# A change to a kernel

A Trainium2 kernel in raw Bass. Each change is traced through the code before it is run; then its result is given, and at the end why.

## The inputs

From the reference program:

~~~python
D_MODEL = 1024
BATCH = 1
SEQ = 256
DEPTH = 2
HEAD_DIM = 64
D_MIX = D_MODEL
SSM_WIDTH = D_MIX // 4
SSM_CH = 16
SSM_GROUPS = SSM_WIDTH // SSM_CH
SSM_STATE = 64
ATTN_HEADS = (D_MIX - SSM_WIDTH) // (2 * HEAD_DIM)
MLA_HEADS = ATTN_HEADS
MLA_NOPE = HEAD_DIM
MLA_ROPE = HEAD_DIM // 2
MLA_V = HEAD_DIM
MLA_Q_RANK = 192
MLA_KV_RANK = 128
NSA_HEADS = ATTN_HEADS
NSA_KV_HEADS = 2
NSA_REP = NSA_HEADS // NSA_KV_HEADS
NSA_DIM = HEAD_DIM
CMP_BLOCK = 32
CMP_STRIDE = 16
SEL_BLOCK = 64
SEL_TOPN = 8
WINDOW = 256
REL_BUCKETS = 32
REL_MAX_DIST = 128
XATTN_HEADS = 4
XATTN_DIM = D_MODEL // XATTN_HEADS
MEM_TOKENS = 256
FF_DENSE = 2816
N_EXPERTS = 8
TOP_K = 2
FF_EXPERT = 3584
Q_BLOCK = 128
ROPE_THETA = 10000.0
EPS = 1e-6
NEG_INF = -1e30
FORCE = 1e9
N_DENSE = (DEPTH + 1) // 2
N_MOE = DEPTH // 2
MLA_WIDTH = MLA_HEADS * MLA_V
NSA_WIDTH = NSA_HEADS * NSA_DIM
IN_COLS = sum(IN_SPLITS)
kernel_name = "hymba_s5_mla_nsa_moe_trunk"
~~~

The reference program's inputs, by name, type and shape:

~~~text
x: float32 [1, 256, 1024]
mem: float32 [1, 256, 1024]
w_in: float32 [2, 1024, 1778]
w_out: float32 [2, 1024, 1024]
mix_norm: float32 [2, 1024]
out_norm: float32 [2, 1024]
ssm_a_re: float32 [2, 16, 64]
ssm_a_im: float32 [2, 16, 64]
ssm_b_re: float32 [2, 16, 64, 16]
ssm_b_im: float32 [2, 16, 64, 16]
ssm_c_re: float32 [2, 16, 16, 64]
ssm_c_im: float32 [2, 16, 16, 64]
ssm_d: float32 [2, 256]
ssm_log_dt: float32 [2, 16]
ssm_w_glu: float32 [2, 256, 256]
mla_q_norm: float32 [2, 192]
mla_w_uq: float32 [2, 192, 576]
mla_kv_norm: float32 [2, 128]
mla_w_ukv: float32 [2, 128, 768]
nsa_cmp_pe: float32 [2, 2, 32, 64]
nsa_cmp_w1: float32 [2, 2, 2048, 64]
nsa_cmp_w2: float32 [2, 2, 64, 64]
rel_bias: float32 [32, 6]
xattn_norm: float32 [2, 1024]
mem_norm: float32 [2, 1024]
xattn_wq: float32 [2, 1024, 1024]
xattn_wkv: float32 [2, 1024, 2048]
xattn_wo: float32 [2, 1024, 1024]
ffn_norm: float32 [2, 1024]
dense_w_gate: float32 [1, 1024, 2816]
dense_w_up: float32 [1, 1024, 2816]
dense_w_down: float32 [1, 2816, 1024]
moe_router: float32 [1, 1024, 8]
moe_w_gate: float32 [1, 8, 1024, 3584]
moe_w_up: float32 [1, 8, 1024, 3584]
moe_w_down: float32 [1, 8, 3584, 1024]
final_norm: float32 [1024]
~~~

## The kernel

This version passes the check below. Parts that the changes do not touch are left out, as marked.

~~~python
import math
from contextlib import ExitStack
import concourse.bass as bass
from concourse import mybir
import numpy as np
ALU = mybir.AluOpType
ACT = mybir.ActivationFunctionType
AX = mybir.AxisListType
F32 = mybir.dt.float32
F32R = mybir.dt.float32r
U32 = mybir.dt.uint32
I32 = mybir.dt.int32
P = 128
D = 1024
KD = D // P
T = 256
TT = T // P
# ... lines 18 to 26 left out
FD, FE = 2816, 3584
NE = 8
PIECE = 256
DENSE_PIECES, MOE_PIECES = FD // PIECE, FE // PIECE
# ... lines 31 to 33 left out
RING = 6
SLOT = 2048
COMMON = 27
DENSE_CHUNKS = 3 * DENSE_PIECES
MOE_CHUNKS = 3 * MOE_PIECES
LAYER_CHUNKS = COMMON + DENSE_CHUNKS
assert LAYER_CHUNKS % RING == 0 and MOE_CHUNKS % RING == 0
CHUNKS = LAYER_CHUNKS + COMMON + NE * MOE_CHUNKS
MOE_FIRST = LAYER_CHUNKS + COMMON
# ... lines 43 to 49 left out
C_MIX, C_OUT, C_XN, C_MEM, C_FFN = 0, 8, 16, 24, 32
# ... lines 51 to 130 left out
NAMES = [j[0] for j in JOBS]
assert len(set(NAMES)) == len(NAMES)
# ... lines 133 to 143 stand in the diff
    def __getitem__(self, name):
        return self.sems[name]
    def at(self, name, n):
        return self.turn * MOE_COUNTS[name] + n
def trunk(nc, x, mem, weights, lparams, consts, onehot, relb, fgain, out, scratch, biasline, routed, expert_out, mem_cols):
    with ExitStack() as ctx:
# ... lines 150 to 153 left out
        def over(name, shape, of, at=0):
            return nc.alloc_sbuf_tensor_at(name, shape, F32R, offset=place[of] + 4 * at)
        def sem(name):
            return ctx.enter_context(nc.semaphore(name))
        ring = sb("ring", [P, RING, SLOT])
        attn = sb("attn", [P, 3 * SLOT])
        h = sb("h", [P, TT, D])
        row = sb("row", [P, TT, D])
# ... lines 162 to 195 left out
        upper = over("upper", [P, 3, SLOT], "attn")
        lower = over("lower", [P, RING, SLOT], "ring")
# ... lines 198 to 210 left out
        flag = sb("flag", [1, 1], I32)
# ... lines 212 to 217 left out
        ident = cs("ident")
# ... lines 219 to 221 left out
        half = cs("half")
# ... lines 223 to 237 left out
        bigf = big[:, :, :, :].rearrange("p a b n -> p (a b n)")
# ... lines 239 to 259 left out
        ss = small[:, 0:8]
        rstd = small[:, 8:16]
# ... lines 262 to 272 left out
        ssh = small[:, 436:440]
# ... lines 274 to 278 left out
        banks = [ctx.enter_context(nc.psum_tensor(f"bank{i}", [P, 512], F32)) for i in range(8)]
        ob = [banks[5], banks[6]]
        yb = banks[7]
        landed = [sem(f"landed{i}") for i in range(RING)]
        weights_used = sem("weights_used")
# ... lines 284 to 287 left out
        cols_landed = sem("cols_landed")
        lp_landed = sem("lp_landed")
# ... lines 290 to 295 stand in the diff
        mem_kept = sem("mem_kept")
        mem_back = sem("mem_back")
# ... lines 298 to 347 left out
        route_pe = sem("route_pe")
        flag_ready = sem("flag_ready")
# ... lines 350 to 356 stand in the diff
        zeroed = sem("zeroed")
        def index(name):
# ... lines 359 to 369 left out
        def wait_tile(eng, l, name):
# ... lines 371 to 373 left out
            else:
                eng.wait_ge(weights_used, l * LAYER_CHUNKS + RING + c + 1)
# ... lines 376 to 380 left out
        def f32(ap):
            return ap.bitcast(F32)
# ... lines 383 to 392 left out
        def layer_chunk_upper(act, l, c):
            act.wait_ge(landed[c % RING], 16 * (LAYER_CHUNKS // RING * l + c // RING + 1))
            if c >= 2:
                before = c - 1 if c == MEM_FIRST else c - 2
                act.wait_ge(weights_used, l * LAYER_CHUNKS + RING + before + 1)
            elif l:
                act.wait_ge(weights_used, RING + LAYER_CHUNKS - 2 + c)
            act.activation(upper_slot(c), ring[:, c % RING, :], ACT.Copy).then_inc(wt_upper[l], 1)
        def layer_chunk_lower(dve, l, c):
            dve.wait_ge(wt_upper[l], c + 1)
            dve.tensor_tensor(lower[:, c % RING, :], ring[:, c % RING, :], f32(upper_slot(c)), ALU.subtract).then_inc(wt_split[l], 1)
        hr = bigf[:, 0:1024].rearrange("p (b t n) -> p b t n", b=2, t=TT)
        gs = bigf[:, 2048:3072].rearrange("p (b t n) -> p b t n", b=2, t=TT)
        def third(q):
            return (q + 2) % 3
        def upper_part(act, land, first, c, turns, used, base, done):
            q = first + c
            act.wait_ge(land[q % RING], 16 * (q // RING + 1 + turns))
            if base is not None:
                act.wait_ge(used, base)
            act.activation(upper[:, third(q), :], ring[:, q % RING, :], ACT.Copy).then_inc(done, 1)
# ... lines 414 to 417 left out
        def dense_pe(pe, last_rows, last_columns):
            f0 = COMMON
            def part(i, half, n):
# ... lines 421 to 445 left out
            def down(i, n, start=False, between=None):
# ... lines 447 to 459 left out
                ins.then_inc(weights_used, 1)
            def step(i, n, start=False, between=None):
                part(i + 1, 0, n + 1)
                turn(i, n)
                part(i + 1, 1, n + 1)
                down(i, n, start, between=between)
# ... lines 466 to 476 left out
            def last_down():
# ... lines 478 to 481 left out
                for nn in range(2):
                    for t in range(TT):
# ... lines 484 to 488 left out
                        ins.then_inc(weights_used if (nn, t) == (1, TT - 1) else dense_done, 1)
            return last_down
        lg = bigf[:, 3072:3088].rearrange("p (t e) -> p t e", t=TT)
        sel = bigf[:, 3088:3104].rearrange("p (t e) -> p t e", t=TT)
        comb = bigf[:, 3104:3120].rearrange("p (t e) -> p t e", t=TT)
        rank = bigf[:, 3120:3136].rearrange("p (t e) -> p t e", t=TT)
# ... lines 495 to 501 left out
        before = cs("before")
        ones = cs("ones")
        def route_on_pe(pe, last_rows, last_columns):
# ... lines 505 to 512 left out
            ins.then_inc(route_pe, 1)
            pe.wait_ge(route, 1)
            pe.matmul(banks[6][:, 0:16], before, sel16, start=True, stop=False, skip_group_check=True)
# ... lines 516 to 521 stand in the diff
        slot8 = bigf[:, 3200:3216].rearrange("p (t e) -> p t e", t=TT)
        over8 = bigf[:, 3216:3232].rearrange("p (t e) -> p t e", t=TT)
        base8 = bigf[:, 3232:3240]
        choice = bigf[:, 3264:3296].rearrange("p (t c e) -> p t c e", t=TT, c=2)
        picked = bigf[:, 3296:3328].rearrange("p (t c e) -> p t c e", t=TT, c=2)
        pos4 = bigf[:, 3328:3332]
        over4 = bigf[:, 3332:3336]
        src4 = bigf[:, 3336:3340]
        oh = xvf[:, 0:256].rearrange("p (t j) -> p t j", t=TT)
# ... lines 531 to 536 stand in the diff
                return upper[:, third(first + c), :], lower[:, (first + c) % RING, :]
            def part(i, half, buf, count):
                up, lo = operands(3 * i - 1 + half, count)
                for k in range(4):
                    w = slice(k * 512, (k + 1) * 512)
                    kk = 4 * half + k
                    ins = split_product(pe, banks[i % 2][:, :], xeu[buf][:, kk, :], xel[buf][:, kk, :], up[:, w], lo[:, w],
                                        half == 0 and k == 0, half == 1 and k == 3)
                ins.then_inc(used, 1)
            def turn(i, g):
# ... lines 547 to 549 left out
                ins.then_inc(m["htr"], 1)
            def down(i, g, start=False, stop=False, final=False, between=None):
                up, lo = operands(3 * i + 2 if final else 3 * i + 4, 3 * g + (3 if final else 5))
                pe.wait_ge(m["ht"], m.at("ht", g + 1))
# ... lines 554 to 561 left out
                ins.then_inc(used, 1)
            def gather_first():
                pe.wait_ge(row_ready[1], 4)
                pe.wait_ge(m["onehot"], m.at("onehot", 1))
                for k in range(KD):
# ... lines 567 to 569 left out
                    if k == KD // 2 - 1:
                        ins.then_inc(m["half"], 1)
                ins.then_inc(m["gathered"], 1)
            def turn_rows(e, buf, loads):
                pe.wait_ge(m[f"rows{buf}"], m.at(f"rows{buf}", 16 * loads))
                pe.wait_ge(m["xe"], m.at("xe", e))
                for k in range(KD):
                    ins = pe.transpose(banks[5 + k // 4][:, (k % 4) * P:(k % 4 + 1) * P], xr[:, buf, k * P:(k + 1) * P], ident)
                ins.then_inc(m["gathered"], 1)
            def turn_onehot():
                pe.wait_ge(m["onehot"], m.at("onehot", 2))
                for t in range(TT):
# ... lines 582 to 594 stand in the diff
                turn(i, g)
                part(i + 1, 1, after, 3 * g + 4)
                if start:
                    pe.wait_ge(m["y"], m.at("y", e + 1))
                down(i, g, start, stop, between=between)
            def expert(e, buf, loads=None):
                step(0, e, 0, buf, buf, start=True)
                step(1, e, 1, buf, buf)
                with pe.Fori(1, N // 2 - 1) as r:
# ... lines 604 to 609 left out
                if loads is not None:
                    step(0, e, N - 2, buf, buf)
                    pe.wait_ge(m["xe"], m.at("xe", e + 2))
# ... lines 613 to 617 left out
            for half in range(2):
                if half == 0:
                    pe.wait_ge(m["xe_half"], m.at("xe_half", 1))
                else:
                    pe.wait_ge(m["xe"], m.at("xe", 1))
                pe.wait_ge(m["split"], m.at("split", half + 1))
                up, lo = upper[:, third(first + half), :], lower[:, (first + half) % RING, :]
                for k in range(4):
                    w = slice(k * 512, (k + 1) * 512)
                    kk = 4 * half + k
                    ins = split_product(pe, banks[0][:, :], xeu[0][:, kk, :], xel[0][:, kk, :], up[:, w], lo[:, w],
                                        half == 0 and k == 0, half == 1 and k == 3)
                ins.then_inc(used, 1)
            with pe.Fori(0, NE // 2 - 1) as pair:
                expert(2 * pair, 0, pair + 1)
                expert(2 * pair + 1, 1, pair + 1)
# ... lines 634 to 640 stand in the diff
                if first and c == 0:
                    wait_tile(act, 0, "xp3")
                upper_part(act, landed, COMMON, c, r, weights_used,
                           (None if c == 0 else RING + COMMON) if first else RING + COMMON + c - 2 + 6 * r, upper_done)
            def silu(i, n):
                if isinstance(n, int) and n == 0:
                    act.wait_ge(rstd_ready[0], 5)
                for t in range(TT):
                    if t == 0:
                        act.wait_ge(gu_done, n + 1)
                    else:
                        act.wait_ge(weights_used, RING + COMMON + (2 if isinstance(n, int) and n == 0 else 3 * n + 1))
                    if not (isinstance(n, int) and n == 0):
                        act.wait_ge(hid_done, TT * (n - 1) + t + 1)
                    act.activation(gs[:, i % 2, t, :], banks[5 + t][:, 0:256], ACT.Silu,
                                   scale=rstd[:, t:t + 1]).then_inc(silu_done, 1)
            def copy_units(i, n):
                act.wait_ge(hT_tr, n + 1)
                if not (isinstance(n, int) and n < 2):
                    act.wait_ge(weights_used, RING + COMMON + 3 * n - 1)
                act.activation(htu[:, i % 2, :], banks[7][:, :], ACT.Copy).then_inc(units_upper, 1)
            def step(i, n, r=0, chunks=3):
                copy_units(i, n)
                up(3 * i + 5, r)
                silu(i + 1, n + 1)
                for c in range(1, chunks):
                    up(3 * i + 5 + c, r)
# ... lines 668 to 678 left out
            with act.Fori(1, e) as r:
# ... lines 680 to 683 left out
            next_trigonometry()
            step(1, 2 * e + 1, e)
# ... lines 686 to 692 stand in the diff
                           (None if c == 0 else base) if isinstance(e, int) and isinstance(r, int) and e == 0 and c < 3 else free,
                           m["upper"])
            def silu(i, g):
                act.wait_ge(used, base + (2 if isinstance(g, int) and g == 0 else 3 * g + 1))
                act.activation(gs[:, i % 2, 0, :], banks[i % 2][:, 0:256], ACT.Silu).then_inc(m["silu"], 1)
            def copy_units(i, g):
                act.wait_ge(m["htr"], m.at("htr", g + 1))
                act.activation(htu[:, i % 2, 0:256], banks[2][:, 0:256], ACT.Copy).then_inc(m["ht_up"], 1)
            def copy_onehot():
                act.wait_ge(m["oh_t"], m.at("oh_t", 1))
                act.activation(ohT, banks[7][:, 0:256], ACT.Copy).then_inc(m["oh"], 1)
            def gathered(e, buf):
                first_rows = isinstance(e, int) and e == 0
                if first_rows:
                    act.wait_ge(m["half"], m.at("half", 1))
                for k in range(KD):
                    if k == (KD // 2 if first_rows else 0):
                        act.wait_ge(m["gathered"], m.at("gathered", e + 1))
                    act.activation(xeu[buf][:, k, :], banks[5 + k // 4][:, (k % 4) * P:(k % 4 + 1) * P], ACT.Copy,
                                   scale=cols[:, C_FFN + k:C_FFN + k + 1]).then_inc(m["xe_up"], 1)
# ... lines 713 to 721 stand in the diff
                copy_units(i, g)
                up(c, e, r)
                silu(i + 1, g + 1)
                for j in range(1, chunks):
                    up(c + j, e, r)
            def expert(e, buf, more=True):
                step(0, e, 0)
                step(1, e, 1)
                with act.Fori(1, N // 2 - 1) as r:
                    step(0, e, 2 * r, r)
                    step(1, e, 2 * r + 1, r)
                if more:
                    gathered(e + 1, 1 - buf)
                    step(0, e, N - 2, c=3 * (N - 2) + 5)
                    step(1, e, N - 1, c=3 * (N - 1) + 5)
                    expert_rows(e, MOE_CHUNKS * e + 3 * N + 2)
                else:
# ... lines 739 to 744 stand in the diff
                wait_tile(act, 1, "xp3")
            else:
                act.wait_ge(used, base)
            up(0, 0)
            up(1, 0)
            features()
# ... lines 751 to 760 left out
        def dense_dve(dve, last_half, next_angles):
            def low(c, n=0):
                lower_part(dve, COMMON, c, upper_done, c + 1 + n, split_done)
            def product(i, n):
                for t in range(TT):
                    dve.wait_ge(silu_done, TT * n + t + 1)
                    if t == 0 and not (isinstance(n, int) and n < 2):
                        dve.wait_ge(hT_tr, n - 1)
                    dve.scalar_tensor_tensor(hr[:, i % 2, t, :], banks[5 + t][:, 256:512], rstd[:, t:t + 1], gs[:, i % 2, t, :],
                                             ALU.mult, ALU.mult).then_inc(hid_done, 1)
            def units(i, n):
                dve.wait_ge(units_upper, n + 1)
                dve.tensor_tensor(htl[:, i % 2, :], banks[7][:, :], f32(htu[:, i % 2, :]), ALU.subtract).then_inc(hT_done, 1)
            def step(i, n, r=0, chunks=3):
                units(i, n)
                low(3 * i + 5, 6 * r)
                product(i + 1, n + 1)
                for c in range(1, chunks):
                    low(3 * i + 5 + c, 6 * r)
# ... lines 780 to 798 left out
            for n in range(2):
                for t in range(TT):
                    if (n, t) == (1, TT - 1):
                        dve.wait_ge(weights_used, RING + LAYER_CHUNKS)
                    else:
                        dve.wait_ge(dense_done, 2 * n + t + 1)
                    hs = h[:, t, n * 512:(n + 1) * 512]
                    dve.tensor_tensor(hs, hs, banks[2 * t + n][:, :], ALU.add).then_inc(ffn_added, 1)
        def router_on_dve(dve):
            n = [0]
            def link(ins):
                n[0] += 1
                ins.then_inc(ar1, 1)
                dve.wait_ge(ar1, n[0])
# ... lines 813 to 816 left out
            def choose():
# ... lines 818 to 829 left out
                dve.tensor_tensor(sel, comb, oh1, ALU.add).then_inc(route, 1)
                dve.wait_ge(route_pe, 2)
                link(dve.tensor_copy(rank, banks[6][:, 0:16].rearrange("p (t e) -> p t e", t=TT)))
            def differences():
                dve.wait_ge(rstd_ready[1], 5)
                link(dve.tensor_tensor(wd[:, 0:2], top[:, :, 1], top[:, :, 0], ALU.subtract))
                dve.tensor_tensor(wd[:, 0:2], wd[:, 0:2], rstd[:, 0:2], ALU.mult).then_inc(route, 1)
# ... lines 837 to 839 left out
                dve.tensor_scalar(flag[0:1, 0:1], eight[0:1, 10:11], float(P) + 0.5, None, ALU.is_gt).then_inc(flag_ready, 1)
            def shares():
                dve.wait_ge(flag_ready, 1)
# ... lines 843 to 850 left out
        def moe_dve(dve, m, tile, first, choose, differences, shares):
            places = cs("iota")[:, tile * P:(tile + 1) * P]
# ... lines 853 to 856 left out
            def gathered(e, buf):
                for k in range(KD):
# ... lines 859 to 862 left out
                    if k == KD // 2 - 1 and isinstance(e, int) and e == 0:
                        ins.then_inc(m["xe_half"], 1)
                ins.then_inc(m["xe"], 1)
            def low(c, e, n=0):
                lower_part(dve, first, c, m["upper"], m.at("upper", MOE_CHUNKS * e + c + 1 + n), m["split"])
            def product(i, g):
                dve.wait_ge(m["silu"], m.at("silu", g + 1))
                dve.tensor_tensor(hr[:, i % 2, 0, :], gs[:, i % 2, 0, :], banks[i % 2][:, 256:512], ALU.mult).then_inc(m["hid"], 1)
            def units(i, g):
                dve.wait_ge(m["ht_up"], m.at("ht_up", g + 1))
                dve.tensor_tensor(htl[:, i % 2, 0:256], banks[2][:, 0:256], f32(htu[:, i % 2, 0:256]),
                                  ALU.subtract).then_inc(m["ht"], 1)
            def step(i, e, n, r=0, c=None, chunks=3):
                c = 3 * i + 5 if c is None else c
                g = N * e + n
                units(i, g)
                low(c, e, 6 * r)
                product(i + 1, g + 1)
# ... lines 881 to 892 stand in the diff
                with dve.Fori(1, N // 2 - 1) as r:
                    step(0, e, 2 * r, r)
                    step(1, e, 2 * r + 1, r)
                gathered(e + 1, 1 - buf)
                step(0, e, N - 2, c=3 * (N - 2) + 5)
                step(1, e, N - 1, c=3 * (N - 1) + 5)
# ... lines 899 to 921 stand in the diff
            differences()
            low(1, 0)
# ... lines 924 to 927 left out
            product(0, 0)
            low(4, 0)
            with dve.Fori(0, NE // 2 - 1) as pair:
                expert(2 * pair, 0)
# ... lines 932 to 939 stand in the diff
            def link(ins):
                n[0] += 1
                ins.then_inc(m["index"], 1)
                pool.wait_ge(m["index"], m.at("index", n[0]))
            def load(e):
                pool.dma_start(xr[:, e % 2, :], routed[e * P:(e + 1) * P, :]).then_inc(m[f"rows{e % 2}"], 16)
            pool.sem_inc(m["ye_free"], 1)
# ... lines 947 to 966 left out
            link(pool.tensor_scalar(src4, pos4, float((NE - 1) * P), None, ALU.min))
            link(pool.tensor_copy(from_slot[:, :], src4))
            assert n[0] == INDEX_STEPS
            for t in range(TT):
                for c in range(2):
                    j = 2 * t + c
                    pool.indirect_dma_start(routed[:, :], bass.IndirectOffsetOnAxis(ap=to_slot[:, j:j + 1], axis=0),
                                            row[:, t, :], None).then_inc(m["sent"], 16)
            pool.wait_ge(m["sent"], m.at("sent", 64))
# ... lines 976 to 983 stand in the diff
                if e + 3 < NE:
                    load(e + 3)
                pool.wait_ge(m["y"], m.at("y", e + 2))
                pool.dma_start(expert_out[e * P:(e + 1) * P, :], ye).then_inc(m["stored"], 16)
                pool.wait_ge(m["stored"], m.at("stored", 16 * (e + 1)))
                pool.sem_inc(m["ye_free"], 1)
            for j in range(4):
                pool.indirect_dma_start(fetched[:, j, :], None, expert_out[:, :],
                                        bass.IndirectOffsetOnAxis(ap=from_slot[:, j:j + 1], axis=0)).then_inc(m["fetched"], 16)
        block = ctx.enter_context(nc.Block())
        @block.sync
        def _(sp):
            sp.dma_start(ident, consts[:, 0:P]).then_inc(cst_landed, 16)
            sp.dma_start(h[:, :, :], x.rearrange("(t p) n -> p t n", p=P)).then_inc(x_landed, 16)
            ncols = LP["cols"][1]
            def load(q, chunk):
                sp.wait_ge(weights_used, q + 1)
                sp.dma_start(ring[:, q % RING, :], weights[chunk]).then_inc(landed[q % RING], 16)
            def load_round(r, first, chunk):
                for s in range(RING):
                    sp.wait_ge(weights_used, r * RING + (first + s + 1))
                    sp.dma_start(ring[:, (first + s) % RING, :], weights[chunk + r * RING + s]).then_inc(landed[(first + s) % RING], 16)
            for s in range(RING):
                load(s, s)
                if s == 0:
                    sp.wait_ge(cst_landed, 16)
                    sp.dma_start(cst[:, P:], consts[:, P:]).then_inc(cst_landed, 16)
                if s == 1:
                    sp.dma_start(memrows, mem.rearrange("(t p) n -> p t n", p=P)).then_inc(mem_landed, 16)
            sp.wait_ge(p_dve, 2)
            sp.dma_start(biasline[:, :], biasrow).then_inc(s_scr, 16)
            load(RING, RING)
            sp.dma_start(lp[:, ncols:], lparams[0][:, ncols:]).then_inc(lp_landed, 16)
            for q in range(RING + 1, 2 * RING):
                load(q, q)
            with sp.Fori(2, CHUNKS // RING) as r:
# ... lines 1020 to 1035 stand in the diff
            def finish(name, ins):
                ins.then_inc(mm_done[l] if JOBS[index(name)][2] is None else weights_used, 1)
            def turn_blocks(stage, src, tiles, t):
# ... lines 1039 to 1110 left out
            for l in range(L):
# ... lines 1112 to 1394 left out
                    last_down = dense_pe(pe, last_rows, last_columns)
                else:
# ... lines 1397 to 1405 stand in the diff
        @block.scalar
        def _(act):
            A = act.activation
            seq = [0]
            def link(ins):
                seq[0] += 1
                ins.then_inc(act_seq, 1)
                act.wait_ge(act_seq, seq[0])
            def drained(ins):
                ins.then_inc(act_drained[l], 1)
            def transposes_upper(l, stage, gain, tiles=range(4), to=colr):
                for i in tiles:
                    wait_tile(act, l, f"{stage}T{i}")
                    for k in range(2):
                        kk = 2 * i + k
                        ins = A(to[:, kk, :], bank(f"{stage}T{i}")[:, k * T:(k + 1) * T], ACT.Copy,
                                scale=cols[:, gain + kk:gain + kk + 1])
# ... lines 1423 to 1430 left out
            def memory_scale():
                act.wait_ge(p_pool, 1)
                for t in range(TT):
                    A(memrows[:, t, :], memrows[:, t, :], ACT.Copy, scale=rstd[:, 6 + t:7 + t]).then_inc(p_act, 1)
            def memory_drain(i):
                act.wait_ge(p_pe, 1 + (2 if i == 0 else 4))
                A(memraw[:, 2 * i:2 * i + 2, :], banks[5 + i % 3][:, :], ACT.Copy).then_inc(p_act, 1)
            act.dma_start(lp[:, 0:LP["cols"][1]], lparams[0][:, 0:LP["cols"][1]]).then_inc(cols_landed, 16)
            act.dma_start(pt[0:33, 0, :], onehot).then_inc(bias_landed, 16)
# ... lines 1440 to 1445 stand in the diff
                ins.then_inc(squared[l], 1)
            for l in range(L):
                xh = columns[l]
                if l:
                    act.wait_ge(hid_done, TT * DENSE_PIECES)
                    act.wait_ge(ftab_ready[l], 1)
                    A(bigf[:, 2048:4096], rowf, ACT.Copy).then_inc(ftab_ready[l], 1)
# ... lines 1453 to 1493 left out
                A(z[:, 1, 192:320], z[:, 1, 192:320], ACT.Copy, scale=rstd[:, 5:6]).then_inc(z_ready[l], 1)
# ... lines 1495 to 1499 left out
                for k in range(KD):
                    A(xh[:, k, :], memraw[:, k, :], ACT.Copy, scale=cols[:, C_MEM + k:C_MEM + k + 1]).then_inc(mem_upper[l], 1)
# ... lines 1502 to 1533 left out
                def exponentials(i):
# ... lines 1535 to 1538 left out
                    A(p[:, 128:384], p[:, 128:384], ACT.Exp, bias=mx[:, a + 1:a + 2], scale=-1.0,
                      accum_out=sums[:, a + 1:a + 2]).then_inc(prob_ready[l], 1)
# ... lines 1541 to 1593 left out
                for i in range(XH):
                    wait_tile(act, l, f"xq{i}")
                    drained(A(xq[:, 2 * i:2 * i + 2, :], bank(f"xq{i}")[:, :], ACT.Copy))
# ... lines 1597 to 1602 left out
                for i in range(XH):
                    wait_tile(act, l, f"xo{i}")
                    A(xor[:, 2 * i:2 * i + 2, :], bank(f"xo{i}")[:, :], ACT.Copy).then_inc(tr_upper[l], 1)
# ... lines 1606 to 1614 left out
                def rows_and_weights():
                    act.wait_ge(rstd_ready[l], 5)
                    for t in range(TT):
                        A(row[:, t, :], h[:, t, :], ACT.Copy, scale=rstd[:, t:t + 1]).then_inc(row_ready[l], 1)
                    act.wait_ge(route, 2)
                    A(wd[:, 0:2], wd[:, 0:2], ACT.Exp).then_inc(route, 1)
                if l == 0:
                    dense_act(act, first_features, last_features, next_steps, lambda: trigonometry(1))
# ... lines 1623 to 1638 stand in the diff
            def link(ins):
                seq[0] += 1
                ins.then_inc(dve_seq, 1)
                dve.wait_ge(dve_seq, seq[0])
# ... lines 1643 to 1646 left out
            def tt(out, a, b, op):
                return dve.tensor_tensor(out, a, b, op)
            def squares(src, junk, to):
                return dve.tensor_tensor_reduce(junk, src, src, 1.0, 0.0, ALU.mult, ALU.add, to)
            def mean_eps(a, n, width):
                return dve.tensor_scalar(ss[:, a:a + n], ss[:, a:a + n], 1.0 / width, EPS, ALU.mult, ALU.add)
# ... lines 1653 to 1667 left out
            def angles(l):
# ... lines 1669 to 1683 left out
                dve.tensor_scalar(ab, ab, 1.0, math.pi / 2, ALU.mult, ALU.add).then_inc(par_ready[l], 1)
# ... lines 1685 to 1704 left out
            for l in range(L):
# ... lines 1706 to 1941 left out
                def add_half(stage, n, t):
                    wait_tile(dve, l, f"{stage}{n}_{t}")
                    hs = h[:, t, n * 512:(n + 1) * 512]
                    drained(tt(hs, hs, bank(f"{stage}{n}_{t}")[:, :], ALU.add))
                def half_squares(stage, n, t):
                    settled(f"{stage}{n}_{t}")
                    hs = h[:, t, n * 512:(n + 1) * 512]
# ... lines 1949 to 2039 left out
                    choose()
                if l == 0:
# ... lines 2042 to 2061 stand in the diff
            def link(ins):
                seq[0] += 1
                ins.then_inc(pool_seq, 1)
                pool.wait_ge(pool_seq, seq[0])
            def tt(out, a, b, op):
                return pool.tensor_tensor(out, a, b, op)
            def power(a, n, counter):
                tt(rstd[:, a:a + n], ss[:, a:a + n], half[:, 0:1].broadcast_to([P, n]), ALU.pow).then_inc(counter, 1)
# ... lines 2070 to 2087 left out
            for l in range(L):
# ... lines 2089 to 2111 left out
                for j in range(8):
# ... lines 2113 to 2119 left out
                    pool.sem_inc(state_ready[l], 1)
# ... lines 2121 to 2126 left out
                if l == 0:
# ... lines 2128 to 2134 left out
                    pool.dma_start(routed[0:NE * P, :].rearrange("(e p) n -> p e n", p=P),
                                   gz.unsqueeze(1).broadcast_to([P, NE, D])).then_inc(zeroed, 16)
                    pool.dma_start(expert_out[(NE - 1) * P:(NE - 1) * P + 1, :], gz[0:1, :]).then_inc(zeroed, 16)
                    pool.wait_ge(zeroed, 32)
                    pool.wait_ge(next_lp_landed, 16)
                    tables(1, *(f.rearrange("p (j n) -> p j n", j=8) for f in (colf, rowf)), bigf[:, 3072:4096])
                    for m in (1, 2, 4, 8, 16, 32, 64):
                        link(double(m))
                    double(128).then_inc(ftab_ready[1], 1)
# ... lines 2144 to 2158 stand in the diff
        at, w = CS[name]
        c[:a.shape[0], at:at + w] = a
    p = np.arange(P)
    put("ident", np.eye(P, dtype=np.float32))
# ... lines 2163 to 2213 left out
        for now, after in zip(flat, flat[1:]):
# ... lines 2215 to 2255 left out
        at, w = LP[name]
# ... lines 2257 to 2261 left out
    for at, name in ((C_MIX, "mix_norm"), (C_OUT, "out_norm"), (C_XN, "xattn_norm"), (C_MEM, "mem_norm"), (C_FFN, "ffn_norm"),
                     (C_ARE, "ssm_a_re"), (C_AIM, "ssm_a_im"), (C_D, "ssm_d"), (C_KVN, "mla_kv_norm")):
# ... lines 2264 to 2298 left out
    at, w = CS["router"]
# ... lines 2300 to 2317 left out
~~~

## The check

Each version is built for the chip and then run in the instruction-level simulator with its race detector on. The run must end, and the outputs must be finite and agree with the reference within bounds. A version can fail by a data race, a semaphore race, a deadlock, NaN or inf, wrong values, a read of memory that it has not written, or a refusal by the build. The simulator fills memory that was never written with NaN and refuses most reads of bytes that still belong to an earlier tile.

## Change 1, to the kernel above

~~~diff
--- before.py
+++ after.py
@@ -133,11 +133,12 @@
 DRAINS = {e: [j[0] for j in JOBS if j[1] == e] for e in ("act", "dve")}
 PLAIN = [j[0] for j in JOBS if j[2] is None]
 INDEX_STEPS = 18
+SUM_ORDER = (2, 0, 3, 1)
 MOE_COUNTS = {"onehot": 2, "gathered": NE, "xe": NE, "oh_t": 1, "oh": 1, "silu": NE * MOE_PIECES, "hid": NE * MOE_PIECES,
-              "htr": NE * MOE_PIECES, "ht": NE * MOE_PIECES, "ht_up": NE * MOE_PIECES, "y": NE + 1, "scat": 4, "added": 4,
+              "htr": NE * MOE_PIECES, "ht": NE * MOE_PIECES, "ht_up": NE * MOE_PIECES, "y": NE + 1, "scat": 4,
               "upper": NE * MOE_CHUNKS, "split": NE * MOE_CHUNKS, "xe_up": NE * KD, "index": INDEX_STEPS, "sent": 64,
               "rows0": 16 * (NE // 2 - 1), "rows1": 16 * (NE // 2), "stored": 16 * (NE - 1), "ye_free": NE, "fetched": 64,
-              "merged": 4, "half": 1, "xe_half": 1}
+              "merged": 8, "half": 1, "xe_half": 1, "y_half": 1}
 class ExpertPass:
     def __init__(self, sems, turn):
         self.sems, self.turn = sems, turn
@@ -290,6 +291,8 @@
         next_lp_landed = sem("next_lp_landed")
         s_scr = sem("s_scr")
         s_out = sem("s_out")
+        scaled_first = sem("scaled_first")
+        scaled_second = sem("scaled_second")
         bias_spread = sem("bias_spread")
         bias_back = sem("bias_back")
         rows_read = sem("rows_read")
@@ -350,7 +353,6 @@
         moe_sems = {n: sem(f"moe_{n}") for n in MOE_COUNTS}
         moe = [ExpertPass(moe_sems, i) for i in range(2)]
         flag_again = sem("flag_again")
-        final_ready = sem("final_ready")
         p_dve, p_act, p_pool, p_pe = sem("p_dve"), sem("p_act"), sem("p_pool"), sem("p_pe")
         f_dve, f_act, f_pool = sem("f_dve"), sem("f_act"), sem("f_pool")
         fg_landed = sem("fg_landed")
@@ -516,6 +518,7 @@
             pe.matmul(banks[6][:, 8:16], ones, sel[:, 0, :], start=False, stop=True, skip_group_check=True).then_inc(route_pe, 1)
             pe.matmul(banks[7][:, 16:24], ones, sel[:, 0, :], start=True, stop=False)
             pe.matmul(banks[7][:, 16:24], ones, sel[:, 1, :], start=False, stop=True).then_inc(route_pe, 1)
+        out_rows = out.rearrange("(t p) n -> p t n", p=P)
         xr = memraw[:, :, :].rearrange("p (b k) n -> p b (k n)", b=2)
         fetched = lp[:, 128:128 + 4 * D].rearrange("p (j n) -> p j n", j=4)
         fg = lp[:, 128 + 4 * D:128 + 5 * D]
@@ -531,6 +534,7 @@
         ohT = xvf[:, 256:512]
         ye = xkf[:, 1024:2048]
         N = MOE_PIECES
+        sums_in = [banks[i] for i in (5, 6, 7, 2)]
         def moe_pe(pe, m, used, first):
             def operands(c, count):
                 pe.wait_ge(m["split"], m.at("split", count))
@@ -582,13 +586,18 @@
                     ins = pe.transpose(banks[7][:, t * P:(t + 1) * P], oh[:, t, :], ident)
                 ins.then_inc(m["oh_t"], 1)
             def scatter_last():
-                pe.wait_ge(m["y"], m.at("y", NE + 1))
+                pe.wait_ge(m["merged"], m.at("merged", 8))
                 pe.wait_ge(m["oh"], m.at("oh", 1))
-                for t in range(TT):
-                    for nn in range(2):
-                        q = 2 * t + nn
-                        pe.matmul(banks[(5, 6, 7, 2)[q]][:, :], ohT[:, t * P:(t + 1) * P], ye[:, nn * 512:(nn + 1) * 512],
-                                  start=True, stop=True).then_inc(m["scat"], 1)
+                for q in SUM_ORDER:
+                    pe.matmul(sums_in[q][:, :], ident, h[:, q // 2, (q % 2) * 512:(q % 2 + 1) * 512], start=True, stop=False)
+                for n, q in enumerate(SUM_ORDER):
+                    t, nn = q // 2, q % 2
+                    if n == 0:
+                        pe.wait_ge(m["y_half"], m.at("y_half", 1))
+                    if n == TT:
+                        pe.wait_ge(m["y"], m.at("y", NE + 1))
+                    pe.matmul(sums_in[q][:, :], ohT[:, t * P:(t + 1) * P], ye[:, nn * 512:(nn + 1) * 512],
+                              start=False, stop=True).then_inc(m["scat"], 1)
             def step(i, e, n, buf, after, start=False, stop=False, between=None):
                 g = N * e + n
                 part(i + 1, 0, after, 3 * g + 3)
@@ -634,7 +643,6 @@
             expert(NE - 2, 0, NE // 2)
             expert(NE - 1, 1)
             scatter_last()
-            pe.wait_ge(m["added"], m.at("added", 4))
         def dense_act(act, first_features, last_features, next_steps, next_trigonometry):
             def up(c, r=0):
                 first = c < 3 and isinstance(r, int)
@@ -686,7 +694,7 @@
             step(DENSE_PIECES - 3, DENSE_PIECES - 3)
             step(DENSE_PIECES - 2, DENSE_PIECES - 2, chunks=1)
             copy_units(DENSE_PIECES - 1, DENSE_PIECES - 1)
-        def moe_act(act, m, used, base, land, first, features):
+        def moe_act(act, m, used, base, land, first, features, before_rows):
             def up(c, e, r=0):
                 free = base + MOE_CHUNKS * e + c - 2 + 6 * r
                 upper_part(act, land, first, c, e * (MOE_CHUNKS // RING) + r, used,
@@ -713,9 +721,10 @@
             def expert_rows(e, chunks):
                 act.wait_ge(used, base + chunks)
                 act.wait_ge(m["ye_free"], m.at("ye_free", e + 1))
-                for nn in range(2):
-                    ins = act.activation(ye[:, nn * 512:(nn + 1) * 512], banks[3 + nn][:, :], ACT.Copy)
-                ins.then_inc(m["y"], 1)
+                first, last = (act.activation(ye[:, nn * 512:(nn + 1) * 512], banks[3 + nn][:, :], ACT.Copy) for nn in range(2))
+                if isinstance(e, int) and e == NE - 1:
+                    first.then_inc(m["y_half"], 1)
+                last.then_inc(m["y"], 1)
             def step(i, e, n, r=0, c=None, chunks=3):
                 c = 3 * i + 5 if c is None else c
                 g = N * e + n
@@ -739,6 +748,7 @@
                     copy_onehot()
                     step(0, e, N - 2, c=3 * (N - 2) + 5, chunks=1)
                     copy_units(1, N * e + N - 1)
+                    before_rows()
                     expert_rows(e, MOE_CHUNKS * e + MOE_CHUNKS)
             act.sem_inc(m["y"], 1)
             if first == MOE_FIRST:
@@ -881,12 +891,14 @@
                 for j in range(1, chunks):
                     low(c + j, e, 6 * r)
             def merge(j):
-                t, c = j % TT, j // TT
+                c, q = j // 4, j % 4
+                t, s = q // 2, slice((q % 2) * 512, (q % 2 + 1) * 512)
                 dve.wait_ge(m["fetched"], m.at("fetched", 64))
                 if c:
-                    dve.wait_ge(m["merged"], m.at("merged", j - TT + 1))
+                    dve.wait_ge(m["merged"], m.at("merged", q + 1))
                 w = wd[:, 2 + t:3 + t] if c == 0 else wd[:, t:t + 1]
-                dve.scalar_tensor_tensor(h[:, t, :], fetched[:, 2 * t + c, :], w, h[:, t, :], ALU.mult, ALU.add).then_inc(m["merged"], 1)
+                dve.scalar_tensor_tensor(h[:, t, s], fetched[:, 2 * t + c, s], w, h[:, t, s],
+                                         ALU.mult, ALU.add).then_inc(m["merged"], 1)
             def expert(e, buf):
                 step(0, e, 0)
                 step(1, e, 1)
@@ -899,23 +911,25 @@
             def expert_last(e):
                 step(0, e, 0)
                 step(1, e, 1)
-                with dve.Fori(1, N // 2 - 3) as r:
+                with dve.Fori(1, N // 2 - 5) as r:
                     step(0, e, 2 * r, r)
                     step(1, e, 2 * r + 1, r)
-                for n in range(N - 6, N - 2):
+                for n in range(N - 10, N - 2):
                     step(n % 2, e, n, c=3 * n + 5)
-                    merge(n - (N - 6))
-                step(0, e, N - 2, c=3 * (N - 2) + 5, chunks=1)
+                    merge(n - (N - 10))
+                units(0, N * e + N - 2)
+                last_low(3 * N - 1, e, 0)
+                product(1, N * e + N - 1)
+                last_low(3 * N - 1, e, 1)
                 units(1, N * e + N - 1)
-            def add_last():
-                dve.wait_ge(m["merged"], m.at("merged", 4))
-                for t in range(TT):
-                    for nn in range(2):
-                        q = 2 * t + nn
-                        dve.wait_ge(m["scat"], m.at("scat", q + 1))
-                        hs = h[:, t, nn * 512:(nn + 1) * 512]
-                        dve.scalar_tensor_tensor(hs, banks[(5, 6, 7, 2)[q]][:, :], comb[:, t, NE - 1:NE], hs,
-                                                 ALU.mult, ALU.add).then_inc(m["added"], 1)
+            def last_low(c, e, part):
+                q = first + c
+                if part == 0:
+                    dve.wait_ge(m["upper"], m.at("upper", MOE_CHUNKS * e + c + 1))
+                s = slice(part * SLOT // 2, (part + 1) * SLOT // 2)
+                ins = dve.tensor_tensor(lower[:, q % RING, s], ring[:, q % RING, s], f32(upper[:, third(q), s]), ALU.subtract)
+                if part == 1:
+                    ins.then_inc(m["split"], 1)
             low(0, 0)
             choose()
             onehot_first()
@@ -932,8 +946,6 @@
                 expert(2 * pair + 1, 1)
             expert(NE - 2, 0)
             expert_last(NE - 1)
-            add_last()
-            dve.wait_ge(m["added"], m.at("added", 4))
         def moe_pool(pool, m, tile):
             places = cs("iota")[:, tile * P:(tile + 1) * P]
             n = [0]
@@ -976,8 +988,9 @@
             load(1)
             load(2)
             pool.wait_ge(m["gathered"], m.at("gathered", 1))
+            pool.wait_ge(m["xe"], m.at("xe", 1))
             for t in range(TT):
-                ins = pool.tensor_scalar(oh[:, t, :], places, rank[:, t, NE - 1:NE], sel[:, t, NE - 1:NE], ALU.is_equal, ALU.mult)
+                ins = pool.tensor_scalar(oh[:, t, :], places, rank[:, t, NE - 1:NE], comb[:, t, NE - 1:NE], ALU.is_equal, ALU.mult)
             ins.then_inc(m["onehot"], 1)
             for e in range(NE - 1):
                 pool.wait_ge(m["gathered"], m.at("gathered", e + 2))
@@ -1020,16 +1033,17 @@
                 load_round(r, 0, 0)
             for q in range(CHUNKS // RING * RING, CHUNKS):
                 load(q, q)
-            sp.wait_ge(flag_again, 1)
+            sp.wait_ge(flag_ready, 1)
             v = sp.value_load(flag[0:1, 0:1], min_val=0, max_val=1)
             with sp.If(v == 1):
+                sp.wait_ge(flag_again, 1)
                 with sp.Fori(0, NE * MOE_CHUNKS // RING) as r:
                     load_round(r, CHUNKS, MOE_FIRST)
             with sp.Else():
                 sp.nop()
-            sp.wait_ge(final_ready, 2)
-            sp.dma_start(out.rearrange("(t p) n -> p t n", p=P), row[:, :, :]).then_inc(s_out, 16)
-            sp.wait_ge(s_out, 16)
+            sp.wait_ge(scaled_first, 1)
+            sp.dma_start(out_rows[:, 0, :], row[:, 0, :]).then_inc(s_out, 16)
+            sp.wait_ge(s_out, 32)
         @block.tensor
         def _(pe):
             mm = pe.matmul
@@ -1397,9 +1411,10 @@
                     wait_drained(pe, l, "fT1")
                     route_on_pe(pe, last_rows, last_columns)
                     moe_pe(pe, moe[0], weights_used, MOE_FIRST)
-            pe.wait_ge(flag_again, 1)
+            pe.wait_ge(flag_ready, 1)
             v = pe.value_load(flag[0:1, 0:1], min_val=0, max_val=1)
             with pe.If(v == 1):
+                pe.wait_ge(flag_again, 1)
                 moe_pe(pe, moe[1], weights_used, CHUNKS)
             with pe.Else():
                 pe.nop()
@@ -1440,6 +1455,10 @@
             act.dma_start(pt[0:33, 1, 0:NH], relb).then_inc(bias_landed, 16)
             act.wait_ge(cols_landed, 16)
             step_lengths(0)
+            seen = []
+            def read_flag():
+                act.wait_ge(flag_ready, 1)
+                return act.value_load(flag[0:1, 0:1], min_val=0, max_val=1)
             def row_squares():
                 for t in range(TT):
                     ins = A(row[:, t, :], h[:, t, :], ACT.Square, accum_out=ss[:, t:t + 1])
@@ -1623,16 +1642,22 @@
                     layer_chunk_upper(act, 1, 0)
                     layer_chunk_upper(act, 1, 1)
                 else:
-                    moe_act(act, moe[0], weights_used, RING + MOE_FIRST, landed, MOE_FIRST, rows_and_weights)
-            act.wait_ge(flag_again, 1)
-            v = act.value_load(flag[0:1, 0:1], min_val=0, max_val=1)
-            with act.If(v == 1):
-                moe_act(act, moe[1], weights_used, RING + CHUNKS, landed, CHUNKS, lambda: None)
+                    moe_act(act, moe[0], weights_used, RING + MOE_FIRST, landed, MOE_FIRST, rows_and_weights,
+                            lambda: seen.append(read_flag()))
+            def finish(m):
+                for n, q in enumerate(SUM_ORDER):
+                    act.wait_ge(m["scat"], m.at("scat", n + 1))
+                    A(bigf[:, q * 512:(q + 1) * 512], sums_in[q][:, :], ACT.Square, accum_out=ssh[:, q:q + 1]).then_inc(f_act, 1)
+                act.wait_ge(f_pool, 1)
+                A(row[:, 1, :], row[:, 1, :], ACT.Copy, scale=rstd[:, 1:2]).then_inc(scaled_second, 1)
+                act.wait_ge(scaled_second, 1)
+                act.dma_start(out_rows[:, 1, :], row[:, 1, :]).then_inc(s_out, 16)
+            with act.If(seen[0] == 0):
+                finish(moe[0])
             with act.Else():
-                act.nop()
-            act.wait_ge(f_pool, 1)
-            for t in range(TT):
-                A(row[:, t, :], h[:, t, :], ACT.Copy, scale=rstd[:, t:t + 1]).then_inc(f_act, 1)
+                act.wait_ge(flag_again, 1)
+                moe_act(act, moe[1], weights_used, RING + CHUNKS, landed, CHUNKS, lambda: None, lambda: None)
+                finish(moe[1])
         @block.vector
         def _(dve):
             seq = [0]
@@ -2042,20 +2067,34 @@
                     dense_dve(dve, last_half, lambda: angles(1))
                 else:
                     moe_dve(dve, moe[0], 0, MOE_FIRST, last_half_and_choose, differences, shares)
-            dve.sem_inc(flag_again, 1)
+            def finish(m):
+                dve.wait_ge(fg_landed, 16)
+                def weighted(n):
+                    q = SUM_ORDER[n]
+                    s = slice((q % 2) * 512, (q % 2 + 1) * 512)
+                    return tt(row[:, q // 2, s], sums_in[q][:, :], fg[:, s], ALU.mult)
+                for n in range(3):
+                    dve.wait_ge(f_act, n + 1)
+                    weighted(n)
+                dve.wait_ge(f_act, 4)
+                link(tt(ss[:, 0:2], ssh[:, 0:4:2], ssh[:, 1:4:2], ALU.add))
+                mean_eps(0, 2, D).then_inc(f_dve, 1)
+                link(weighted(3))
+                dve.wait_ge(f_pool, 1)
+                dve.tensor_scalar(row[:, 0, :], row[:, 0, :], rstd[:, 0:1], None, ALU.mult).then_inc(scaled_first, 1)
+            dve.wait_ge(flag_ready, 1)
             v = dve.value_load(flag[0:1, 0:1], min_val=0, max_val=1)
-            with dve.If(v == 1):
+            at_flag = seq[0]
+            with dve.If(v == 0):
+                finish(moe[0])
+            seq[0] = at_flag
+            with dve.Else():
+                for n, q in enumerate(SUM_ORDER):
+                    dve.wait_ge(moe[0]["scat"], n + 1)
+                    link(dve.tensor_copy(h[:, q // 2, (q % 2) * 512:(q % 2 + 1) * 512], sums_in[q][:, :]))
+                dve.sem_inc(flag_again, 1)
                 moe_dve(dve, moe[1], 1, CHUNKS, *[lambda: None] * 3)
-            with dve.Else():
-                dve.nop()
-            for t in range(TT):
-                squares(h[:, t, :], bigf[:, t * D:(t + 1) * D], ss[:, t:t + 1]).then_inc(f_dve, 1)
-            dve.wait_ge(f_dve, 2)
-            mean_eps(0, 2, D).then_inc(f_dve, 1)
-            dve.wait_ge(fg_landed, 16)
-            for t in range(TT):
-                dve.wait_ge(f_act, t + 1)
-                tt(row[:, t, :], row[:, t, :], fg, ALU.mult).then_inc(final_ready, 1)
+                finish(moe[1])
         @block.gpsimd
         def _(pool):
             seq = [0]
@@ -2144,15 +2183,20 @@
                 else:
                     pool.dma_start(fg, fgain.broadcast_to([P, D])).then_inc(fg_landed, 16)
                     moe_pool(pool, moe[0], 0)
-            pool.wait_ge(flag_again, 1)
+            def finish():
+                pool.wait_ge(f_dve, 1)
+                power(0, 2, f_pool)
+            pool.wait_ge(fg_landed, 16)
+            pool.wait_ge(flag_ready, 1)
             v = pool.value_load(flag[0:1, 0:1], min_val=0, max_val=1)
-            with pool.If(v == 1):
+            at_flag = seq[0]
+            with pool.If(v == 0):
+                finish()
+            seq[0] = at_flag
+            with pool.Else():
+                pool.wait_ge(flag_again, 1)
                 moe_pool(pool, moe[1], 1)
-            with pool.Else():
-                pool.nop()
-            pool.wait_ge(f_dve, 3)
-            power(0, 2, f_pool)
-            pool.wait_ge(fg_landed, 16)
+                finish()
 def constants():
     c = np.zeros((P, CSW), np.float32)
     def put(name, a):
~~~

### Trace

1. Hunks, in diff order.
 - `SUM_ORDER`; `MOE_COUNTS` drops `added`, makes `merged` 8 and adds `y_half`.
 - Semaphores `scaled_first` and `scaled_second` are added; `final_ready` goes.
 - `out_rows` views `out`; `sums_in` is banks 5, 6, 7, 2.
 - `scatter_last` (PE): seeds each bank with `ident` times `h`, then adds `ohT` times `ye`. The `added` wait goes.
 - `moe_act`: `before_rows` hook, and `y_half` after the first half of `ye`.
 - `moe_dve`: `merge` works by half rows, eight trips; `last_low` cuts chunk 41 in two; `add_last` goes.
 - `moe_pool`: `oh` uses `comb` instead of `sel`, after a wait on `xe`.
 - SP, PE, ACT, DVE, Pool: the flag is read after `flag_ready`, and the repeat on SP, PE, ACT and Pool waits on `flag_again`.
 - The final norm is rewritten over `f_act`, `f_dve`, `f_pool`, `row`, `ssh`; the output leaves in two DMAs on `s_out`.

2. Loop bounds in `expert_last`. N = 3584/256 = 14. `dve.Fori(1, N // 2 - 5)` is `Fori(1, 2)`, so r = 1 gives steps 2 and 3. `range(N - 10, N - 2)` is 4 to 11, with c = 17, 20, ..., 38, each also covering c+1 and c+2, so 38, 39, 40 last. Chunk 41 is left to `last_low(3 * N - 1, ...)`. Steps 0 and 1 come first. All pieces are covered; merges are j = 0 to 7, matching `"merged": 8`.

3. Does splitting chunk 41 break the `split` count or stall PE? Part 0 waits `upper` at 42e+42 and has no increment; part 1 increments once, so the total stays 42 per expert. Between them stands `product(1, N*e+13)`, which needs `silu`, hence products from chunks 38 and 39 (`part(13, half)` uses 3·13−1+half). Chunk 41 is needed only by the final `down` (3·13+2). No cycle. Its slices are 0:1024 and 1024:2048 of `lower`, which shares the `ring` bytes at identical positions. Part 1 is later on the strict FIFO vector queue, so its completion covers part 0. Closed.

4. `merge`. For j = 0..3, c = 0, q = j; for j = 4..7, c = 1, wait `merged` ≥ q+1. At j = 4 it waits 1, the instruction that wrote the same half of `h`; at j = 7 it waits 4. `fetched[:, 2*t+c, s]` and weights `2+t` or `t` keep the old pairing. Could the earlier first merge, at step 4, deadlock? `fetched` follows pool's e = 6 trip, which waits `y` 8: the start increment plus experts 0 to 6. Expert 6 needs nothing from DVE's step 4 of expert 7. ACT's expert 7 rows wait `ye_free` 8, which is one plus seven stores. Closed.

5. `scatter_last`. PE waits `merged` 8, then `oh`, then writes banks 7, 5, 2, 6 in `SUM_ORDER`, without first waiting for `y`. Are those banks still being read? Bank 7 held the one-hot transposes: ACT's copy carries `oh`, which is waited. Banks 5 and 6 held gathered rows: `xe` for expert 7 was waited before its products. Bank 2 held the last `htr` transposes: ACT's copy precedes DVE's `units`, and the final `down` waits `ht` 14·7+14 = 112. All drained. ACT's `expert_rows` reads banks 3 and 4 only.

6. Accumulation. The four `start=True` matmuls are in four different banks, so no `first_mm` clears another group's bits; the Trainium skill's PSUM page puts the cleared region at one bank times the written quadrants. Each later `start=False` adds to its own bank. The sum is h + (weighted one-hot) × ye. Trips: n = 0, q = 2, bank 7, ye columns 0:512, wait `y_half`; n = 1, q = 0, bank 5, same half; n = 2, q = 3, bank 2, second half after `y` 9; n = 3, q = 1, bank 6. `y_half` rises once per pass, since only `NE - 1` is a Python int there. Closed. `ident` and `h` are SBUF operands; whether their dtypes round is set by the omitted `sb` and `cs`. `h` comes from the same allocator as `ring`, from which `ACT.Copy` into the F32R `upper` takes a rounded part and the subtraction a remainder; that points to a full-precision allocator default.

7. Weight moved into `oh`. Formerly `comb[:, t, NE-1]` multiplied the result per token; now it multiplies the one-hot row before transposition, the same algebra. Is `comb` final when Pool reads it? `choose` uses it as a temporary (`tensor_tensor(sel, comb, oh1, ALU.add)`) and `shares` finishes it. Pool waits `xe` 1, issued at the end of DVE's `gathered(0, 0)`. That call and `shares` both stand in the left-out lines between `low(1, 0)` and `product(0, 0)`, so their order is not printed. A `shares` after `gathered` would race; the wait has no evident purpose other than covering `comb`. This is the residual risk. Pool's new wait cannot cycle, because loads 1 and 2 are already issued and `onehot` 2 is needed only later. In the repeat `shares` is empty and `comb` is unchanged.

8. Flag paths. `flag_ready` is raised once by `differences`; every engine waits for 1 and then loads the value. ACT loads before its last `expert_rows`, outside any loop, once, into `seen[0]`. If v = 1: DVE copies four banks into `h` after each `scat` count, links each, then raises `flag_again`. SP, PE, ACT and Pool wait on that before repeating. PE read `h` before raising `scat`, so the overwrite is ordered. If v = 0 nothing waits on `flag_again`. Resetting `seq[0] = at_flag` is right, since only one branch runs. Closed.

9. Final norm. ACT squares bank q after `scat` n+1 and raises `f_act`; DVE reads the same bank only at `f_act` n+1. So PE, ACT and DVE are never together in one bank. The squares go to `bigf[0:2048]`, which includes `hr` (0:1024). PE's last `hr` read precedes `scat` in program order and the skill's TensorE page has matmuls complete in order. `gs` begins at 2048 and `comb` at 3104, so neither is hit.

10. Sums and scaling. `ssh[:, 0:4:2]` is q = 0, 2, the first halves of rows 0 and 1; `1:4:2` is q = 1, 3. Their sum is linked, then `mean_eps` raises `f_dve` to 1, Pool's power raises `f_pool`. ACT scales `row[:, 1, :]`: its halves q = 2 and 3 are n = 0 and 2, issued on DVE before `mean_eps`, so `f_pool` covers them. Is q = 1 (n = 3), after `f_dve`, a hazard? It writes `row[:, 0, ...]`, and DVE itself scales that row after `link(weighted(3))` and `f_pool`. Disjoint from ACT. Closed.

11. Output. SP sends row 0 after `scaled_first`; ACT sends row 1 after `scaled_second`. Both raise `s_out` by 16, and the only wait is 32, the total of all increments, so no partial mix can meet it. The destinations are disjoint. `fg_landed` is waited by DVE before `fg` is read. `row` was last read by PE's `gather_first` and by the routing scatter; pool's `sent` wait follows the scatter and stands in the chain to DVE, and `scat` covers PE's earlier matmuls.

12. Operands and names: `tt` takes one PSUM and one SBUF input; Pool's new scalar is SBUF. In `expert_rows`, `first` is a local name there, so `up` still sees the parameter. Semaphores grow by one net; the total cannot be formed.

13. Weighing: no certain fault appears. The riskiest new access is Pool's read of `comb`, ordered by `pool.wait_ge(m["xe"], m.at("xe", 1))` provided `shares` precedes `gathered(0, 0)` in the unseen lines. A data race there is the main alternative. The forecast is a pass.

Verdict before the run: it passes the check (chance of passing: 82 in 100).

### Result

The version passed the check.

## Why change 1 passed

A near version failed with a data race:

~~~text
RaceCondition: Single-core race (core 0)
READ(row) without proper synchronization with prior op WRITE(row) which is DVE instruction #1514, but this READ is only synchronized with DVE instructions through #1513.
Prior Instruction I-11383 : DVE TensorTensor out=[dt.float32@row_set+512:[[2048, 128], [1, 512]]] in=[dt.float32@bank6_set:[[512, 128], [1, 512]], dt.float32@lp_set+4736:[[7269, 128], [1, 512]]] op=AluOpType.mult 
[cut]
~~~

From that version to this one:

~~~diff
--- before.py
+++ after.py
@@ -2073,5 +2073,5 @@
                     q = SUM_ORDER[n]
                     s = slice((q % 2) * 512, (q % 2 + 1) * 512)
-                    tt(row[:, q // 2, s], sums_in[q][:, :], fg[:, s], ALU.mult)
+                    return tt(row[:, q // 2, s], sums_in[q][:, :], fg[:, s], ALU.mult)
                 for n in range(3):
                     dve.wait_ge(f_act, n + 1)
@@ -2080,11 +2080,13 @@
                 link(tt(ss[:, 0:2], ssh[:, 0:4:2], ssh[:, 1:4:2], ALU.add))
                 mean_eps(0, 2, D).then_inc(f_dve, 1)
-                weighted(3)
+                link(weighted(3))
                 dve.wait_ge(f_pool, 1)
                 dve.tensor_scalar(row[:, 0, :], row[:, 0, :], rstd[:, 0:1], None, ALU.mult).then_inc(scaled_first, 1)
             dve.wait_ge(flag_ready, 1)
             v = dve.value_load(flag[0:1, 0:1], min_val=0, max_val=1)
+            at_flag = seq[0]
             with dve.If(v == 0):
                 finish(moe[0])
+            seq[0] = at_flag
             with dve.Else():
                 for n, q in enumerate(SUM_ORDER):
@@ -2188,6 +2190,8 @@
             pool.wait_ge(flag_ready, 1)
             v = pool.value_load(flag[0:1, 0:1], min_val=0, max_val=1)
+            at_flag = seq[0]
             with pool.If(v == 0):
                 finish()
+            seq[0] = at_flag
             with pool.Else():
                 pool.wait_ge(flag_again, 1)
~~~

The easiest place to break is row 0 in the new DVE `finish`. `weighted(3)` has q = 1: it multiplies bank 6 by `fg[:, 512:1024]` into `row[:, 0, 512:1024]`. The next compute instruction, `dve.tensor_scalar(row[:, 0, :], ...)`, reads that half on the same engine. `dve.wait_ge(f_pool, 1)` does not cover it, because the chain behind `f_pool` starts at `mean_eps(...).then_inc(f_dve, 1)`, issued before `weighted(3)`. `link(weighted(3))` closes the gap.

The near version had a bare `weighted(3)`. Its message names the write: `row_set+512`, `bank6_set`, `lp_set+4736`; `fg` starts at 128 + 4096 = 4224, and 4224 + 512 = 4736. The read is synchronized only through #1513, likely `mean_eps`, one before #1514. The reader is cut off, but in the printed code only the `tensor_scalar` reads that half with no wait later than `mean_eps`; SP's DMA of row 0 waits for `scaled_first`, which the `tensor_scalar` raises. `return tt(...)` is what gives `link` an instruction to mark.

The rule comes from the message and from the Trainium skill's VectorE page: program order and the DRAIN do not make a same-engine read-after-write safe. On DVE the `at_flag` reset keeps the `Else` count right, since building `finish(moe[0])` also calls `link`; Pool's printed `finish` calls no `link`, so its reset changes nothing. The near version lacked both resets, but its message is the race, and no run shown tests a wrong count.

On a chip. No chip run of this version is shown, and a pass in the simulator leaves that open.

The trace in hindsight. The forecast was right. Step 10 decided it, closing the row 0 hazard on `link(weighted(3))`, though step 13 ranked the `comb` read as riskier.

Step 6's "only `NE - 1` is a Python int there" is a guess: ACT's calls are left out, and the printed `expert(NE - 2, 0, NE // 2)` on PE passes an int too. What limits `y_half` to one increment is `e == NE - 1` in the condition.

Step 7 rested on unseen lines for the order of `shares` and `gathered(0, 0)`; the pass settles that doubt for the simulator. Step 6's precision of `h` was also inferred from the omitted allocator; the passing values show only that it is enough there. Whether the run took the repeat branch is not shown.

To carry over. When a tail is reordered so that one write on VectorE moves after the increment that later waits rest on, check that a same-engine read of that write has its own semaphore wait or an explicit drain before it, since neither program order nor the older wait covers it.
